# A change to a kernel

A Trainium2 kernel in Tile. Each change is traced through the code before it is run; then its result is given, and at the end why.

## The inputs

From the reference program:

~~~python
D_MODEL = 1024
BATCH = 1
SEQ = 1024
DEPTH = 2
GRID_W = 64
CTX_LEN = 256
N_EVEN = (DEPTH + 1) // 2
N_ODD = DEPTH // 2
D_FF = -(-8 * D_MODEL // (3 * 256)) * 256
RMS_EPS = 1e-6
FOURIER_CH = D_MODEL // 2
FOURIER_GROUPS = 4
FOURIER_GDIM = FOURIER_CH // FOURIER_GROUPS
HY_CH = D_MODEL - FOURIER_CH
HY_ORDER = 2
HY_SHORT = 3
HY_BANDS = 16
HY_EMB = 1 + 2 * HY_BANDS
HY_FILTER_HID = 64
HY_FAST_DECAY = 0.3
HY_SLOW_DECAY = 1.5
HY_DECAY_TARGET = 1e-2
AB_IN = FOURIER_CH + (HY_ORDER + 1) * HY_CH
NA_HEADS = 16
NA_HEAD_DIM = D_MODEL // NA_HEADS
NA_KH_MAX = 8
NA_KW = 16
NA_QCOLS = NA_KW
NA_KCOLS = 2 * NA_KW
kernel_name = "hybrid_fnet_hyena_natten_dit"
_drawn_inputs = setup_inputs
def setup_inputs(seed: int = 0) -> dict:
    key = jax.random.key(seed)
    ks = jax.random.split(key, 26)
    D = D_MODEL
    def nrm(k, shape, s):
        return jax.random.normal(k, shape, jnp.float32) * s
    return {
        "x": nrm(ks[0], (BATCH, SEQ, D), 1.0),
        "c": nrm(ks[1], (BATCH, D), 1.0),
        "ctx": nrm(ks[2], (BATCH, CTX_LEN, D), 1.0),
        "c_ctx": nrm(ks[3], (D,), 1.0),
        "ada_w": nrm(ks[4], (DEPTH, D, 6 * D), 0.5 * D ** -0.5),
        "ada_b": nrm(ks[5], (DEPTH, 6 * D), 0.02),
        "norm1_g": 1.0 + nrm(ks[6], (DEPTH, D), 0.02),
        "norm2_g": 1.0 + nrm(ks[7], (DEPTH, D), 0.02),
        "ffn_w_gate": nrm(ks[8], (DEPTH, D, D_FF), D ** -0.5),
        "ffn_w_up": nrm(ks[9], (DEPTH, D, D_FF), D ** -0.5),
        "ffn_w_down": nrm(ks[10], (DEPTH, D_FF, D), D_FF ** -0.5),
        "ab_w_in": nrm(ks[11], (N_EVEN, D, AB_IN), D ** -0.5),
        "ab_w_out": nrm(ks[12], (N_EVEN, FOURIER_CH + HY_CH, D), D ** -0.5),
        "hy_conv_w": nrm(ks[13], (N_EVEN, HY_SHORT, (HY_ORDER + 1) * HY_CH), HY_SHORT ** -0.5),
        "hy_conv_b": nrm(ks[14], (N_EVEN, (HY_ORDER + 1) * HY_CH), 0.02),
        "hy_f_w1": nrm(ks[15], (N_EVEN, HY_EMB, HY_FILTER_HID), HY_EMB ** -0.5),
        "hy_f_b1": nrm(ks[16], (N_EVEN, HY_FILTER_HID), 0.02),
        "hy_f_freq": 1.0 + nrm(ks[17], (N_EVEN, HY_FILTER_HID), 0.02),
        "hy_f_w2": nrm(ks[18], (N_EVEN, HY_FILTER_HID, HY_FILTER_HID), HY_FILTER_HID ** -0.5),
        "hy_f_b2": nrm(ks[19], (N_EVEN, HY_FILTER_HID), 0.02),
        "hy_f_w3": nrm(ks[20], (N_EVEN, HY_FILTER_HID, 2 * HY_ORDER * HY_CH), HY_FILTER_HID ** -0.5),
        "hy_bias": nrm(ks[21], (N_EVEN, HY_ORDER, HY_CH), 0.5),
        "na_w_qkv": nrm(ks[22], (N_ODD, D, 3 * D), D ** -0.5),
        "na_w_out": nrm(ks[23], (N_ODD, D, D), D ** -0.5),
        "na_rpb": nrm(ks[24], (N_ODD, NA_HEADS, 2 * NA_KH_MAX - 1, 2 * NA_KW - 1), 0.1),
        "final_g": 1.0 + nrm(ks[25], (D,), 0.02),
    }
def setup_inputs(seed=0):
    import zlib
    import numpy as np
    out = dict(_drawn_inputs(seed))
    spreads = {}
    factors = {'norm1_g': 8.0,
     'norm2_g': 6.653,
     'hy_conv_b': 8.0,
     'hy_f_w1': 3.333,
     'hy_f_b1': 8.0,
     'hy_f_freq': 8.0,
     'hy_f_w2': 2.947,
     'hy_f_b2': 8.0,
     'hy_f_w3': 3.165,
     'na_rpb': 8.0,
     'final_g': 2.813}
    for name, (base, spread) in spreads.items():
        noise = np.random.default_rng([zlib.crc32(name.encode()), seed]).standard_normal(out[name].shape)
        drawn = base * np.exp(spread * noise) if base else spread * noise
        out[name] = __import__('jax').numpy.asarray(drawn.astype(out[name].dtype))
    for name, factor in factors.items():
        out[name] = (out[name] * factor).astype(out[name].dtype)
    return out
~~~

## The kernel

This version passes the check below. Parts that the changes do not touch are left out, as marked.

~~~python
import math
from contextlib import ExitStack, nullcontext
import numpy as np
import concourse.bass as bass
import concourse.tile as tile
from concourse import mybir
from concourse.masks import make_identity
F32 = mybir.dt.float32
F32R = mybir.dt.float32r
F16 = mybir.dt.float16
AF = mybir.ActivationFunctionType
ALU = mybir.AluOpType
AX = mybir.AxisListType.X
MUL, ADD, SUB, MAX, MIN = ALU.mult, ALU.add, ALU.subtract, ALU.max, ALU.min
P = 128
D = 1024
KB = D // P
LAT = 1024
CTX = 256
NFB = 22
HC = 512
# ... lines 22 to 25 left out
OFF = {0: 0, 1: 512, 3: 512, 4: 768}
KSTART = (0, 8, 24, 32)
PAD_C, PAD_T, SHIFT = 72, 112, 16
BOPS = ("B11", "B21", "T2", "T1", "T3", "B22", "T4")
def _f32(a):
    return np.ascontiguousarray(a, dtype=np.float32)
# ... lines 32 to 42 left out
    st = (np.arange(n, dtype=f) * f(1.0 / (n - 1))).astype(f)
# ... lines 44 to 49 left out
def hyena_consts(L):
    f = np.float32
    H = L // 2
    nb = H // P
# ... lines 54 to 61 left out
    lo = math.log(1e-2) / 1.5
    hi = math.log(1e-2) / 0.3
# ... lines 64 to 71 left out
    ff = [np.cos(pi * ke * l / L), np.cos(pi * ko * l / L), np.sin(pi * ke * l / L), np.sin(pi * ko * l / L)]
    ff[3][0] = np.sin(pi * ko[0] / 2)
# ... lines 74 to 76 left out
    vf = [np.cos(pi * ke * n / L), np.cos(pi * ko * n / L), np.sin(pi * kes * n / L), np.sin(pi * ko * n / L)]
    sc = np.ones((1, H))
    sc[0, 0] = 0.5
    vi = [(vf[0] * sc).T, vf[1].T, (vf[2] * sc).T, vf[3].T]
    order = np.concatenate([np.arange(0, H, 2), np.arange(1, H, 2)])
    for i in (0, 2):
        ff[i], vf[i], vi[i] = ff[i][:, order], vf[i][:, order], vi[i][order]
# ... lines 84 to 94 left out
        for j, part in enumerate(_parts16(m)):
# ... lines 96 to 98 left out
    out = dict(za=z[ia].T, zb=z[ib].T, wa=wa, wb=wb, ff=fwd(ff, False))
    if nb == 1:
        out.update(vf=fwd(vf, True), vi=inv)
        return out
    Q = H // 2
    nq = nb // 2
# ... lines 105 to 126 stand in the diff
    nb = H // P
    sl = np.concatenate([np.arange(0, H, 2), np.arange(1, H, 2)])
    n = np.arange(H)[:, None].astype(np.float64)
    c = np.cos(2 * math.pi * n * sl[None, :] / L)
    s = np.sin(2 * math.pi * n * sl[None, :] / L)
    return sl, c, s, nb
def make_consts():
    out = {}
    hl, hc = hyena_consts(LAT), hyena_consts(CTX)
    z = np.zeros((66, 640), np.float32)
    z[:33, :512], z[:33, 512:] = hl["za"], hc["za"]
    z[33:, :512], z[33:, 512:] = hl["zb"], hc["zb"]
# ... lines 139 to 145 stand in the diff
    fc = np.zeros((2, 4, 2, P, 512), np.float32)
    for i, m in enumerate((c, s)):
        for j, part in enumerate(_hilo(m)):
            fc[i, :, j] = part.reshape(4, P, 512)
    out["fc_l"] = fc
    _, c, s, _ = fourier_consts(CTX)
# ... lines 152 to 158 left out
    cc = np.arange(P)[:, None] * np.arange(P)[None, :] * (2 * math.pi / P)
    for t, L in (("l", LAT), ("c", CTX)):
        g = np.concatenate([np.cos(cc), np.sin(cc)], axis=1) / math.sqrt(L * P)
        h, lo = _hilo(g)
# ... lines 163 to 169 left out
    mk = np.ones((P, 4), np.float32)
    mk[0, 0] = 0.0
# ... lines 172 to 179 left out
    def ap(self, part, b, pc):
        if pc > 2:
            return self.t[(part, b, 1)][:, (pc - 3) * 256:(pc - 2) * 256]
        return self.t[(part, b, pc)]
# ... lines 184 to 190 left out
class Builder:
    def __init__(self, ctx, tc, a, out, taps=None, stop=None):
# ... lines 193 to 199 left out
        self.pt = ent(tc.tile_pool(name="pt", bufs=6))
        self.pko = ent(tc.tile_pool(name="pk", bufs=4))
        self.pw = ent(tc.tile_pool(name="pw", bufs=2))
        self.pp = ent(tc.tile_pool(name="pp", bufs=6, space=bass.MemoryType.PSUM))
        self.pq = ent(tc.tile_pool(name="pq", bufs=2, space=bass.MemoryType.PSUM))
# ... lines 205 to 209 left out
        self.sq = {}
# ... lines 211 to 214 left out
    def nm(self, s):
        self.k += 1
        return f"{s}_{self.k}"
    def S4(self, dt=F32, w=1024):
        return self.p4.tile([P, w], dt, tag="s4", name=self.nm("s4"))
    def S2(self, dt=F32, w=512):
        return self.p2.tile([P, w], dt, tag="s2", name=self.nm("s2"))
    def G(self, dt=F32, w=512):
        return self.pg.tile([P, w], dt, tag="g", name=self.nm("g"))
    def T(self, dt=F32, w=512):
        self.tk = (getattr(self, "tk", 0) + 1) % 8
        if self.tk >= 6 and self.banks == 8 and not hasattr(self, "od"):
            return self.TK(dt, w)
        return self.pt.tile([P, w], dt, tag="t", name=self.nm("t"))
    def TK(self, dt=F32, w=512):
        return self.pko.tile([P, w], dt, tag="tk", name=self.nm("tk"))
    def PS(self):
        self.pk = (self.pk + 1) % self.banks
        return self.PQ() if self.pk >= 6 else self.pp.tile([P, 512], F32, tag="ps", name=self.nm("ps"))
    def PP(self):
        return self.pp.tile([P, 512], F32, tag="ps", name=self.nm("ps"))
    def PQ(self):
        return self.pq.tile([P, 512], F32, tag="pq", name=self.nm("pq"))
    def C(self, w, dt=F32, p=P):
        return self.cp.tile([p, w], dt, name=self.nm("c"), tag=self.nm("ct"))
    def DR(self, shape):
        return self.dr.tile(shape, F32, name=self.nm("d"), tag=self.nm("dt"))
    def ld(self, out, in_):
        self.last_ld = self.nc.sync.dma_start(out, in_).ins
# ... lines 244 to 248 left out
        if self.taps is not None and name in self.taps:
# ... lines 250 to 252 left out
    def mm(self, o, l, r, st, sp):
        self.nc.tensor.matmul(o, l, r, start=st, stop=sp)
    def split(self, src, hi, lo, pool=False):
        nc = self.nc
        self.last_hi = nc.scalar.copy(hi, src).ins
        eng = nc.gpsimd if pool else nc.vector
        self.last_lo = eng.tensor_tensor(lo, src, hi.bitcast(F32), SUB).ins
    def pair2(self, tags=("wh", "wl")):
        return [self.pw.tile([P, 1024], F32R, tag=g, name=self.nm(n)) for g, n in zip(tags, ("wh", "wl"))]
    def shifted(self, tag, name, w=1024):
        return self.pw.tile([P, 1056], F32R, tag=tag, name=self.nm(name))[:, SHIFT:SHIFT + w]
# ... lines 264 to 269 left out
    def weights(self, src, w=1024, cut=False, keep=None, wide=False, load=None):
        st = self.S4() if wide else self.pw.tile([P, 1024], F32, tag="ws", name=self.nm("ws"))
# ... lines 272 to 278 left out
    def mat(self, w, dt=F32R):
        self.mk ^= 1
        return self.pw.tile([P, w], dt, tag=("wh", "wl")[self.mk], name=self.nm("mat"))
    def cmat(self, w, src, view=None, small=False, shift=False):
        if small:
            st, m = self.S2(F16), self.S2(F32R, w)
            self.ld(view(st[:, :w]) if view else st[:, :w], src)
            self.nc.scalar.copy(m, st[:, :w])
            return m
        st = self.pw.tile([P, w], F16, tag="ws", name=self.nm("cs"))
        self.ld(view(st) if view else st, src)
        if shift:
            self.mk ^= 1
            m = self.shifted(("wh", "wl")[self.mk], "mat", w)
        else:
# ... lines 294 to 299 stand in the diff
        self.ldr(m, src)
        return m
    def lin(self, wh, wl, off, ks, x, pcs, view=lambda x: x):
        acc = {pc: self.PS() for pc in pcs}
        n = len(ks)
        for i, kb in enumerate(ks):
            sl = slice(off + i * P, off + (i + 1) * P)
# ... lines 307 to 313 left out
        for pc in (0, 1):
# ... lines 315 to 332 left out
        self.ident = self.C(P)
        make_identity(nc, self.ident)
        self.ones = self.C(P)
# ... lines 336 to 386 left out
        for nb in range(m * 8, m * 8 + 8):
# ... lines 388 to 403 left out
        sl = slice(m * 8, m * 8 + 8)
# ... lines 405 to 417 left out
        if pc not in self.sq:
# ... lines 419 to 422 left out
    def rms_begin(self, pc, accs=None, c0=0):
        nc = self.nc
        n = WID[pc] // P
        accs = accs or self.sq.pop(pc)
        ps = self.PS() if self.banks == 8 else self.PQ()
# ... lines 428 to 431 left out
        c = self.pt.tile([P, 16], F32, tag="st", name=self.nm("st"))
# ... lines 433 to 436 left out
    def rms_end(self, pc, c, copy=True):
# ... lines 438 to 442 left out
        ps = self.PS() if self.banks == 8 else self.PQ()
# ... lines 444 to 449 left out
        cs = [self.rms_begin(pc) for pc in pcs]
# ... lines 451 to 457 left out
        hi, lo = act.ap(0, b, pc), act.ap(1, b, pc)
# ... lines 459 to 461 left out
        for pc, r in zip(pcs, self.rms(pcs)):
            for b in range(KB):
                self.norm_block({b: h.ap(0, b, pc)}, b, pc, l, m, act, r)
    def filter_mlp(self):
# ... lines 466 to 468 left out
        w1 = self.T(F32, P)[:66]
        self.ld(w1, a["w1f"])
        w2 = self.T(F32, P)
# ... lines 472 to 493 left out
        for sq, c0, cw in (("l", 0, 512), ("c", 512, 128)):
            ta, tb = self.S2(F32R, cw), self.S2(F32R, cw)
            cs = slice(c0, c0 + cw)
            nc.scalar.copy(ta[0:64], x[0:64, cs])
            nc.vector.tensor_tensor(ta[64:128], x[0:64, cs], ta[0:64].bitcast(F32), SUB)
            nc.scalar.copy(tb[64:128], x[64:128, cs])
            nc.vector.tensor_tensor(tb[0:64], x[64:128, cs], tb[64:128].bitcast(F32), SUB)
            self.ta[sq], self.tb[sq] = ta, tb
        self.sgn = self.S2(F32R)
        self.ldr(self.sgn, a["sgn"][:, :512])
        self.alt = self.C(4, F32R)
# ... lines 505 to 510 stand in the diff
        nb = 4 if sq == "l" else 1
        w3, st = {}, {}
        for o in os:
            for j in (0, 1):
                st[(o, j)] = self.S2()
                self.ld(st[(o, j)], a["w3"][:, (2 * j + o) * HC:(2 * j + o + 1) * HC])
# ... lines 517 to 525 left out
        for b in range(nb):
            for s, lh in ((0, self.ta[sq]), (1, self.tb[sq])):
                w = self.S2()
                self.ld(w, a["win_" + sq][b, s])
                for o in os:
                    for eo in (0, 1):
# ... lines 532 to 535 left out
                        if sq == "l":
                            if s == 0:
                                raws[o][(b, eo)] = self.S4()
                            t = raws[o][(b, eo)][:, s * 512:(s + 1) * 512]
                        else:
                            t = self.S2()
                        nc.vector.tensor_tensor(t, ps, w, MUL)
# ... lines 543 to 549 stand in the diff
            for b in range(nb):
                t, x = acc if b == 0 else self.S4(), self.S4()
# ... lines 552 to 557 left out
            accs = [acc[:, :512], acc[:, 512:]]
        else:
            accs = [self.T(), self.T()]
            for s in (0, 1):
                x = self.T()
                nc.scalar.activation(accs[s], raw[(0, s, 0)], AF.Abs)
                nc.scalar.activation(x, raw[(0, s, 1)], AF.Abs)
                nc.vector.tensor_tensor(accs[s], accs[s], x, MAX)
        yield
        ps = self.PS()
# ... lines 568 to 597 stand in the diff
                    if b == 0 and i == 0:
                        nc.vector.scalar_tensor_tensor(t, r, m0, f0, op0=MUL, op1=ADD)
                    elif b == 0 and i == 1:
                        nc.vector.scalar_tensor_tensor(t, r, m1, f0, op0=MUL, op1=ADD)
                    elif b == 0 and i == 3:
                        nc.vector.scalar_tensor_tensor(t, f, m0, r, op0=MUL, op1=ADD)
                    else:
                        (nc.vector if sq == "l" else nc.gpsimd).tensor_tensor(t, f, r, ADD if i in (0, 3) else SUB)
                    xh, xl = self.S2(F32R), self.S2(F32R)
                    self.split(t, xh, xl)
                    yield xh, xl, (self.cast if sq == "l" else self.cmat)(2 * nb * P, a["ff_" + sq][i, b])
# ... lines 609 to 616 stand in the diff
                mts = (mt[:, :nb * P], mt[:, nb * P:])
                if i == 0:
                    for j, x in enumerate((xh, xl)):
                        self.mm(fpi[0:2, :], alt, x, b == 0 and j == 0, False)
# ... lines 621 to 626 stand in the diff
                    self.mm(accs[fb], mh, xl, False, False)
                    self.mm(accs[fb], ml, xh, False, b == nb - 1 and i != 0)
                if b < nb - 1:
                    yield
            if i == 0:
                for j in (0, 1):
                    self.mm(fpi[0:2, :], one, fh[j][0:1, :], False, j == 1)
                    for fb in range(nb):
# ... lines 635 to 642 stand in the diff
                self.ld(d[eo], t)
                if i == 0 and fb == 0:
                    nc.vector.tensor_copy(t[0:1, :], fpi[0:1, :])
                    self.ld(d[2], t)
            yield
        for _ in tot:
# ... lines 649 to 658 stand in the diff
            nc.scalar.activation(t[:, :w], acc[pc][:, :w], AF.Identity, scale=w1, bias=bb)
            nc.vector.scalar_tensor_tensor(t[:, 1:w], acc[pc][:, 0:w - 1], w0, t[:, 1:w], op0=MUL, op1=ADD)
            nc.vector.scalar_tensor_tensor(t[:, 0:w - 1], acc[pc][:, 1:w], w2, t[:, 0:w - 1], op0=MUL, op1=ADD)
        nc.vector.scalar_tensor_tensor(z[1][:, 0:1], acc[0][:, 511:512], w0, z[1][:, 0:1], op0=MUL, op1=ADD)
        nc.vector.scalar_tensor_tensor(z[0][:, 511:512], acc[1][:, 0:1], w2, z[0][:, 511:512], op0=MUL, op1=ADD)
        return z
    def in_proj(self, u, fill):
# ... lines 666 to 671 stand in the diff
        order = [0, 1, 2, 3, 4, 5, 6, 7, 8, 9, 12, 13, 14, 15, 10, 11]
        front = self.fourier_front()
        next(front)
        for nb in order:
            wh, wl = self.weights(a["w_in"][nb])
# ... lines 677 to 693 left out
            hb = nb - 4
# ... lines 695 to 699 left out
            else:
                cb = hb - 8
# ... lines 702 to 705 left out
                fr, gr = f[:, 256:][:, ::-1], g[:, 256:][:, ::-1]
                nc.vector.tensor_tensor(t[:, 0:256], f[:, :256], fr, ADD)
                nc.vector.tensor_tensor(t[:, 512:768], f[:, :256], fr, SUB)
                nc.gpsimd.tensor_tensor(t[:, 256:512], g[:, :256], gr, SUB)
                nc.gpsimd.tensor_tensor(t[:, 768:], g[:, :256], gr, ADD)
                self.ab["l"][cb] = t
                t = self.S2(F32, 256)
# ... lines 713 to 845 stand in the diff
        Y = self.Y[("c", o)]
        rn, kap = self.rn[("c", o)], self.kap[("c", o)]
        acc = [t[:, j:j + 256] for t in (self.PQ(), self.PQ()) for j in (0, 256)]
        mats = [(part, fi, i) for part, fams in ((0, (0, 3)), (1, (1, 2))) for fi, i in enumerate(fams)]
        ms = {}
        for part, fi, i in mats:
            ms[i] = self.cmat(512, a["vi_c"][0, i, :, 0:1], lambda t: t.rearrange("p (f c) -> p f c", c=512), False, True)
        for cb in range(4):
            for part, fi, i in mats:
                yh, yl = (q[:, cb * P:(cb + 1) * P] for q in Y[(0, i, 0) if i < 2 else (1, i - 2, 0)])
# ... lines 856 to 860 left out
        for cb in range(4):
            ab = self.ab["c"][cb]
            af, bf = ab[:, :hw], ab[:, H:]
            xt = self.S2(F32, 2 * hw)
# ... lines 865 to 888 left out
        rv = p1[:, 1:H][:, ::-1]
# ... lines 890 to 899 left out
        for src, w in ((pe, H), (po, H), (pm, P)):
# ... lines 901 to 906 left out
        for src, off, nbk in ((prs[0], 0, nb), (prs[1], 128, nb), (prs[2], 0, 1)):
# ... lines 908 to 933 left out
        ps = PS()
# ... lines 935 to 957 left out
    def fourier_out(self, oe, oo, raw, H, T):
        nc = self.nc
        L = 2 * H
# ... lines 961 to 972 left out
        mats, ops = {}, {}
# ... lines 974 to 1021 left out
        mats = {}
# ... lines 1023 to 1050 left out
        todo = [nb for pcs in groups for nb in range(KB)]
# ... lines 1052 to 1142 left out
        wh, wl = self.weights(src, wide=wide)
        return {"A11": (wh[:, :512], wl[:, :512]), "A12": (wh[:, 512:], wl[:, 512:])}
    def wino_weights(self, src, done=None, half=None):
        nc = self.nc
        st = []
# ... lines 1148 to 1155 left out
                st.append(self.pw.tile([P, 1024], F32, tag="ws", name=self.nm("ws")))
# ... lines 1157 to 1160 left out
            wh = self.pw.tile([P, 1024], F32R, tag="wh", name=self.nm("wh"))
            wl = self.pw.tile([P, 1024], F32R, tag="wl", name=self.nm("wl"))
# ... lines 1163 to 1190 left out
        def snap(ps, tile=tile):
# ... lines 1192 to 1198 left out
        pc = self.PS()
# ... lines 1200 to 1227 left out
    def ffn(self, l, u, h, hs, second, after, keep=None, begun={}):
# ... lines 1229 to 1246 left out
        todo = iter(())
# ... lines 1248 to 1328 left out
        def operands(asrc, bsrc, own):
            hi, lo = self.S4(F32R), self.S4(F32R)
            f = lo.bitcast(F32)
            if own:
                f = self.S4() if own == 1 else self.pw.tile([P, 1024], F32, tag="ws", name=self.nm("ws"))
            self.ld(f[:, :512], asrc)
            self.ld(f[:, 512:], bsrc)
            self.split(f, hi, lo)
            return hi, lo
# ... lines 1338 to 1387 left out
        for p, (ak, bk, r, pc, final) in enumerate(seq):
# ... lines 1389 to 1438 left out
                f = self.pw.tile([P, 1024], F32, tag="ws", name=self.nm("ws")) if kb % 3 < 2 else self.S4()
# ... lines 1440 to 1497 left out
        def lin(wh, wl, pc, acc, view=lambda x: x):
# ... lines 1499 to 1523 left out
        acc = {}
        wk = self.aw
        for pc in (0, 1, 2):
# ... lines 1527 to 1539 left out
        for pc in (0, 1):
# ... lines 1541 to 1573 left out
        ahead = 1
# ... lines 1575 to 1588 left out
        for _ in prep:
# ... lines 1590 to 1612 left out
        st = self.pt.tile([P, 16], F32, tag="st", name=self.nm("st"))
        cm, mx, nm, s1, s2, rv = (st[:, 2 * i:2 * i + 2] for i in range(6))
        nc.vector.tensor_reduce(cm, pctx.rearrange("p (i k) -> p i k", i=2), axis=AX, op=MAX)
        pc = self.T()
# ... lines 1617 to 1633 left out
        for k, src, n in turns:
# ... lines 1635 to 1673 left out
        ps = self.PS()
# ... lines 1675 to 1678 left out
        nc.vector.scalar_tensor_tensor(ol, ps, self.vsi, oh.bitcast(F32), op0=MUL, op1=SUB)
# ... lines 1680 to 1690 left out
        tiles = []
# ... lines 1692 to 1696 left out
    def run(self):
# ... lines 1698 to 1709 left out
        xs, rs = {}, {}
# ... lines 1711 to 1758 left out
        mlp, fr = self.filter_mlp(), self.filter_raw("l", raws["l"], (0,))
# ... lines 1760 to 1765 left out
        for _ in range(8):
# ... lines 1767 to 1769 left out
        for i, _ in enumerate(fr):
# ... lines 1771 to 1774 left out
        fr = self.filter_raw("l", raws["l"], (1,))
        for i, _ in enumerate(self.filter_spectrum("l", 0, raws["l"][0])):
# ... lines 1777 to 1790 left out
        for _ in filt:
            pass
        self.banks = 6
        self.Y = {}
        y = Act()
# ... lines 1796 to 1820 stand in the diff
        drain(fl)
        self.banks = 6
        for b in range(8):
            self.tap(f"yl{b}", y.ap(0, b, 0))
# ... lines 1825 to 1872 left out
        for i, _ in enumerate(self.values(u1)):
# ... lines 1874 to 1926 left out
        for i, _ in enumerate(first_part(1)):
# ... lines 1928 to 1934 left out
        drain(self.wino_pair(1, 0, 0, sums, self.G))
# ... lines 1936 to 1970 left out
def host_layout(i):
# ... lines 1972 to 1997 left out
    w1, w2 = f["hy_f_w1"][0], f["hy_f_w2"][0]
    z1 = np.zeros((66, P), np.float32)
    z1[:33, :64], z1[33:, 64:] = w1, w1
    z2 = np.zeros((P, P), np.float32)
    z2[:64, :64], z2[64:, 64:] = w2, w2
    o["w1f"], o["w2f"] = z1, z2
    o["mlpv"] = np.stack([np.tile(f[k][0], 2) for k in ("hy_f_b1", "hy_f_b2", "hy_f_freq")], axis=1)
    o["w3"] = np.concatenate([f["hy_f_w3"][0]] * 2, axis=0)
# ... lines 2006 to 2011 stand in the diff
        for r in range(8):
            row = 8 * hf + r
            rs = min(max(row - 4, 0), 8)
            for c in range(4):
                for w in range(16):
                    qc = 16 * c + w
                    ws = min(max(qc - 8, 0), 48)
                    for kr in range(rs, rs + 8):
                        c0 = (kr - 4 * hf) * 32 + ws - KSTART[c]
# ... lines 2021 to 2041 left out
~~~

## The check

Each version is built for the chip and then run in the instruction-level simulator with its race detector on. The run must end, and the outputs must be finite and agree with the reference within bounds. A version can fail by a data race, a semaphore race, a deadlock, NaN or inf, wrong values, a read of memory that it has not written, or a refusal by the build. The simulator fills memory that was never written with NaN and refuses most reads of bytes that still belong to an earlier tile. Tile gives a tile its slot at its first write; tiles of one tag take their slots in the order in which the code first writes them, while other ready work may be reordered; a deadlock over slots is found when the kernel is built.

## Change 1, to the kernel above

~~~diff
--- before.py
+++ after.py
@@ -105,22 +105,26 @@
     def halves(m, odd_first):
         p, q = (m[:Q] + m[::-1][:Q]) / 2, (m[:Q] - m[::-1][:Q]) / 2
         return np.concatenate([q, p] if odd_first else [p, q])
-    vfe = np.zeros((2, nb, P, 2, nq, P), np.float16)
-    vie = np.zeros((2, P, nb, 2, Q), np.float16)
-    vfo = np.zeros((2, nb, P, 2, nb, P), np.float16)
-    vio = np.zeros((2, P, nb, 2, H), np.float16)
+    vfe = np.zeros((nb, P, 2, 2, nq, P), np.float16)
+    vfo = np.zeros((nb, P, 2, 2, nb, P), np.float16)
+    vie = np.zeros((2, nb, P, 2, Q), np.float16)
+    vio = np.zeros((2, 2, nb, P, 2, Q), np.float16)
     for e in (0, 1):
         for j, part in enumerate(_parts16(vf[2 * e][:Q])):
-            vfe[e, :, :, j] = part.reshape(nq, P, nb, P).transpose(2, 1, 0, 3)
+            vfe[:, :, e, j] = part.reshape(nq, P, nb, P).transpose(2, 1, 0, 3)
         for j, part in enumerate(_parts16(vi[2 * e][:, :Q])):
-            vie[e, :, :, j] = part.reshape(nb, P, Q).transpose(1, 0, 2)
+            vie[e, :, :, j] = part.reshape(nb, P, Q)
         i, swap = (1, True) if e == 0 else (3, False)
         for j, part in enumerate(_parts16(halves(vf[i], swap))):
-            vfo[e, :, :, j] = part.reshape(nb, P, nb, P).transpose(2, 1, 0, 3)
+            vfo[:, :, e, j] = part.reshape(nb, P, nb, P).transpose(2, 1, 0, 3)
         for j, part in enumerate(_parts16(halves(vi[i].T, swap).T)):
-            vio[e, :, :, j] = part.reshape(nb, P, H).transpose(1, 0, 2)
-    out.update(vfe=vfe.reshape(2, nb, P, H), vfo=vfo.reshape(2, nb, P, 2 * H),
-               vie=vie.reshape(2, P, nb, H), vio=vio.reshape(2, P, nb, 2 * H))
+            vio[:, e, :, :, j] = part.reshape(nb, P, 2, Q).transpose(2, 0, 1, 3)
+    vie = vie.reshape(2, 2, nq, P, 2, Q).transpose(1, 3, 0, 2, 4, 5)
+    vio = vio[:, ::-1].transpose(0, 3, 1, 2, 4, 5)
+    out.update(vfe=vfe.reshape(nb, P, 2 * H), vfo=vfo.reshape(nb, P, 4 * H),
+               vke=vie.reshape(2, P, 4 * H), vko=vio.reshape(2, P, 8 * H))
+    for k, v in (("vje", vie), ("vjo", vio)):
+        out[k] = v.reshape(v.shape[:-1] + (2, P)).transpose(5, 0, 1, 2, 3, 4, 6).reshape(2, 2, P, -1)
     return out
 def fourier_consts(L):
     H = L // 2
@@ -139,7 +143,7 @@
     out["zf"] = z
     for t, h in (("l", hl), ("c", hc)):
         out["win_" + t] = np.stack([h["wa"], h["wb"]], axis=1)
-        for k in ("ff", "vf", "vi", "vfe", "vfo", "vie", "vio"):
+        for k in ("ff", "vf", "vi", "vfe", "vfo", "vke", "vko", "vje", "vjo"):
             if k in h:
                 out[k + "_" + t] = h[k]
     _, c, s, _ = fourier_consts(LAT)
@@ -294,6 +298,19 @@
             m = self.mat(w)
         self.nc.scalar.copy(m, st)
         return m
+    def cmat2(self, src, shift=False):
+        st = self.pw.tile([P, 2048], F16, tag="ws", name=self.nm("cs"))
+        self.ld(st, src)
+        out = []
+        for j in (0, 1):
+            if shift:
+                self.mk ^= 1
+                m = self.shifted(("wh", "wl")[self.mk], "mat")
+            else:
+                m = self.mat(1024)
+            self.nc.scalar.copy(m, st[:, j * 1024:j * 1024 + 1024])
+            out.append(m)
+        return out
     def cast(self, w, src):
         self.mj = (self.mj + 1) % 3
         m = self.pw.tile([P, w], F32R, tag=("wh", "wl", "ws")[self.mj], name=self.nm("mat"))
@@ -505,6 +522,7 @@
         self.ldr(self.alt, a["sgn"][:, 512:516])
         self.skip = self.C(8)
         self.ld(self.skip, a["skip"])
+        self.taps0 = {}
         self.frg, self.rn, self.kap = {}, {}, {}
     def filter_raw(self, sq, raws, os=(0, 1)):
         nc, a = self.nc, self.a
@@ -543,7 +561,7 @@
                         raws[o][(b, s, eo)] = t
                 yield
     def filter_sum(self, sq, o, raw):
-        nc = self.nc
+        nc, a = self.nc, self.a
         nb = 4 if sq == "l" else 1
         if sq == "l":
             acc = self.S4()
@@ -568,30 +586,45 @@
         for cb in range(4):
             for s in (0, 1):
                 self.mm(ps[:, cb * 2:cb * 2 + 1], accs[s][:, cb * P:(cb + 1) * P], self.ones[:, 0:1], s == 0, s == 1)
+        if sq == "l":
+            tp = self.PP()
+            for s in (0, 1):
+                self.mm(tp[0:1, :], self.ones[:, 0:1], accs[s], s == 0, s == 1)
+            sk = self.T()
+            self.ld(sk[0:1, :], a["skiprow"][o:o + 1])
+            nc.vector.tensor_tensor(sk[0:1, :], tp[0:1, :], sk[0:1, :], MUL)
+            self.taps0[o] = sk
         nrm, rn, kap = self.C(4), self.C(4), self.C(4)
         nc.vector.tensor_copy(nrm, ps[:, 0:8].rearrange("p (c t) -> p c t", t=2)[:, :, 0])
         nc.vector.tensor_scalar(nrm, nrm, 2.0 * nb * P, None, op0=MUL)
         nc.vector.reciprocal(rn, nrm)
-        nc.vector.scalar_tensor_tensor(kap, nrm, 0.25 if sq == "l" else 0.5, self.skip[:, o * 4:o * 4 + 4], op0=MUL, op1=MUL)
         self.rn[(sq, o)], self.kap[(sq, o)] = rn, kap
+        if sq == "c":
+            nc.vector.scalar_tensor_tensor(kap, nrm, 0.5, self.skip[:, o * 4:o * 4 + 4], op0=MUL, op1=MUL)
     def filter_spectrum(self, sq, o, raw):
         nc, a = self.nc, self.a
         nb = 4 if sq == "l" else 1
         tot = self.filter_sum(sq, o, raw)
         fe, fo, re = raw[(0, 0, 0)], raw[(0, 0, 1)], raw[(0, 1, 0)]
-        f0 = self.T()
-        nc.vector.tensor_copy(f0, fe)
-        nc.vector.tensor_tensor(f0[0:1, :], fe[0:1, :], fo[0:1, :], ADD)
-        nc.vector.tensor_scalar(f0[0:1, :], f0[0:1, :], 0.5, None, op0=MUL)
+        classes = (2, 3, 0, 1) if sq == "l" else (0, 1, 2, 3)
+        f0 = None
         fh = (self.S2(F32R), self.S2(F32R))
         nc.scalar.copy(fh[0][0:1, :], re[0:1, :])
         nc.vector.tensor_tensor(fh[1][0:1, :], re[0:1, :], fh[0][0:1, :].bitcast(F32), SUB)
         m0, m1 = self.mask[:, 0:1], self.mask[:, 1:2]
-        fpi = self.PS()
         alt, one = self.alt[:, 2:4], self.alt[0:1, 0:2]
         fr0 = self.S2()
         def operands():
-            for i in range(4):
+            for i in classes:
+                if i == 0:
+                    f0 = self.T()
+                    nc.vector.tensor_copy(f0, fe)
+                    nc.vector.tensor_tensor(f0[0:1, :], fe[0:1, :], fo[0:1, :], ADD)
+                    if sq == "l":
+                        nc.vector.scalar_tensor_tensor(f0[0:1, :], f0[0:1, :], 0.5, self.taps0[o][0:1, :],
+                                                       op0=MUL, op1=ADD)
+                    else:
+                        nc.vector.tensor_scalar(f0[0:1, :], f0[0:1, :], 0.5, None, op0=MUL)
                 for b in range(nb):
                     f, r = raw[(b, 0, i // 2)], raw[(b, 1, i // 2)]
                     t = self.T()
@@ -609,8 +642,10 @@
             yield None
         ops = operands()
         nxt = next(ops)
-        for i in (0, 1, 2, 3):
+        for i in classes:
             cls, eo = i % 2, i // 2
+            if i == 0:
+                fpi = self.PS()
             accs = [self.PS() for _ in range(nb)]
             for b in range(nb):
                 xh, xl, mt = nxt
@@ -621,6 +656,9 @@
                 nxt = next(ops)
                 if i >= 2:
                     next(tot, None)
+                    if sq == "l" and i == 3 and b == nb - 2:
+                        for _ in tot:
+                            pass
                 for fb in range(nb):
                     mh, ml = (mt[:, fb * P:(fb + 1) * P] for mt in mts)
                     self.mm(accs[fb], mh, xh, b == 0, False)
@@ -635,8 +673,8 @@
                         s0 = fb * P if sq == "l" else 192
                         self.mm(accs[fb], self.sgn[0:1, s0:s0 + P], fh[j][0:1, :], False, j == 1)
             for fb in range(nb):
-                if i < 2:
-                    self.frg[(sq, o, cls, fb)] = self.DR([3 if i == 0 and fb == 0 else 2, P, HC])
+                if (sq, o, cls, fb) not in self.frg:
+                    self.frg[(sq, o, cls, fb)] = self.DR([3 if cls == 0 and fb == 0 else 2, P, HC])
                 d = self.frg[(sq, o, cls, fb)]
                 t = fr0 if i == 0 and fb == 0 else self.S2()
                 nc.scalar.copy(t, accs[fb])
@@ -649,10 +687,10 @@
             pass
     def short_conv(self, acc, hb):
         nc = self.nc
-        cw = self.cw
-        w0, w1, w2, bb = (cw[:, i * 12 + hb:i * 12 + hb + 1] for i in range(4))
         z = {}
-        for pc in (0, 1, 2):
+        for pc in (2, 0, 1):
+            cw = self.cw if pc == 2 or hb >= 8 else self.cws
+            w0, w1, w2, bb = (cw[:, i * 12 + hb:i * 12 + hb + 1] for i in range(4))
             w = WID[pc]
             t = self.S2()
             z[pc] = t
@@ -666,6 +704,11 @@
         nc, a = self.nc, self.a
         self.cw = self.C(48)
         self.ld(self.cw, a["conv"])
+        self.cws = self.C(48)
+        for o in (0, 1):
+            for i in range(4):
+                sl = slice(i * 12 + o * 4, i * 12 + o * 4 + 4)
+                nc.vector.tensor_tensor(self.cws[:, sl], self.cw[:, sl], self.rn[("l", o)], MUL)
         self.pd = [self.DR([P, CTX]) for _ in range(4)]
         self.xd = [[self.DR([P, 1280]) for _ in range(4)] for _ in range(2)]
         self.ab = {"l": [None] * 4, "c": [None] * 4}
@@ -713,133 +756,223 @@
                 nc.vector.tensor_tensor(t[:, :128], z[2][:, :128], z[2][:, 128:256][:, ::-1], ADD)
                 nc.gpsimd.tensor_tensor(t[:, 128:], z[2][:, :128], z[2][:, 128:256][:, ::-1], SUB)
                 self.ab["c"][cb] = t
-    def hy_forward(self, sq, o):
+    def forward_c(self, o):
         nc, a = self.nc, self.a
-        PS, T = (self.PS, self.T) if sq == "l" else (self.PQ, self.T)
-        nb = 4 if sq == "l" else 1
-        ab = self.ab[sq]
+        ab = self.ab["c"]
         tr = []
-        for j in range(2 * nb):
-            ps = PS()
+        for j in (0, 1):
+            ps = self.PQ()
             for cb in range(4):
                 nc.tensor.transpose(ps[:, cb * P:(cb + 1) * P], ab[cb][:, j * P:(j + 1) * P], self.ident)
             hi, lo = self.S2(F32R), self.S2(F32R)
             self.split(ps, hi, lo)
             tr.append((hi, lo))
         yield
-        Y = self.Y[(sq, o)] = {}
-        def operands(i, fb):
-            if nb == 1:
-                return a["vf_c"][i, 0], tr[(i + i // 2) % 2:][:1]
-            if i % 2 == 0:
-                j = 2 * (fb // 2) + 2 * i
-                return a["vfe_l"][i // 2, fb], tr[j:j + 2]
-            return a["vfo_l"][i // 2, fb], tr[4:] if i == 1 else tr[:4]
-        for fb in range(nb):
-            for cls in (0, 1):
-                spec = []
-                for i in (cls, 2 + cls):
-                    src, xs = operands(i, fb)
-                    n = len(xs)
-                    H = n * P
-                    mt = self.cast(2 * H, src) if sq == "l" and o + fb == 0 else self.cmat(2 * H, src)
-                    mh, ml = mt[:, :H], mt[:, H:]
-                    ps = PS()
-                    for b, (xh, xl) in enumerate(xs):
-                        sl = slice(b * P, (b + 1) * P)
-                        self.mm(ps, mh[:, sl], xh, b == 0, False)
-                        self.mm(ps, mh[:, sl], xl, False, False)
-                        self.mm(ps, ml[:, sl], xh, False, b == n - 1)
-                    spec.append(ps)
-                d = self.frg[(sq, o, cls, fb)]
-                fr, g = self.TK(), self.TK()
-                self.ld(fr, d[0])
-                self.ld(g, d[1])
-                fr2 = fr
-                if cls == 0 and fb == 0:
-                    fr2 = self.S2()
-                    self.ld(fr2, d[2])
-                c, s = spec
-                for kind, (x0, x1, op) in enumerate((((c, fr), (s, g), SUB), ((c, g), (s, fr2), ADD))):
-                    t0, t1 = T(), T()
-                    nc.vector.tensor_tensor(t0, x0[0], x0[1], MUL)
-                    nc.vector.tensor_tensor(t1, x1[0], x1[1], MUL)
-                    nc.gpsimd.tensor_tensor(t0, t0, t1, op)
-                    if nb == 4:
-                        key = (kind, cls, fb // 2)
-                        if key not in Y:
-                            Y[key] = (self.S4(F32R), self.S4(F32R))
-                        hi, lo = (q[:, (fb % 2) * 512:(fb % 2) * 512 + 512] for q in Y[key])
-                    else:
-                        hi, lo = self.S2(F32R), self.S2(F32R)
-                        Y[(kind, cls, 0)] = (hi, lo)
-                    self.split(t0, hi, lo)
+        for cls in (0, 1):
+            spec = []
+            for i in (cls, 2 + cls):
+                xh, xl = tr[(i + i // 2) % 2]
+                mt = self.cmat(256, a["vf_c"][i, 0])
+                ps = self.PQ()
+                self.mm(ps, mt[:, :P], xh, True, False)
+                self.mm(ps, mt[:, :P], xl, False, False)
+                self.mm(ps, mt[:, P:], xh, False, True)
+                spec.append(ps)
+            self.combine("c", o, cls, 0, spec)
+            yield
+    def combine(self, sq, o, cls, fb, spec):
+        nc = self.nc
+        Y = self.Y.setdefault((sq, o), {})
+        d = self.frg[(sq, o, cls, fb)]
+        fr, g = self.TK(), self.TK()
+        self.ld(fr, d[0])
+        self.ld(g, d[1])
+        fr2 = fr
+        if cls == 0 and fb == 0:
+            fr2 = self.S2()
+            self.ld(fr2, d[2])
+        c, s = spec
+        for kind, (x0, x1, op) in enumerate((((c, fr), (s, g), SUB), ((c, g), (s, fr2), ADD))):
+            t0, t1 = self.T(), self.T()
+            nc.vector.tensor_tensor(t0, x0[0], x0[1], MUL)
+            nc.vector.tensor_tensor(t1, x1[0], x1[1], MUL)
+            nc.gpsimd.tensor_tensor(t0, t0, t1, op)
+            if sq == "l":
+                key = (kind, cls, fb // 2)
+                if key not in Y:
+                    Y[key] = (self.S4(F32R), self.S4(F32R))
+                hi, lo = (q[:, (fb % 2) * 512:(fb % 2) * 512 + 512] for q in Y[key])
+            else:
+                hi, lo = self.S2(F32R), self.S2(F32R)
+                Y[(kind, cls, 0)] = (hi, lo)
+            self.split(t0, hi, lo)
+    def turned(self):
+        nc = self.nc
+        self.tr = []
+        for j in range(8):
+            ps = self.PS()
+            for cb in range(4):
+                nc.tensor.transpose(ps[:, cb * P:(cb + 1) * P], self.ab["l"][cb][:, j * P:(j + 1) * P], self.ident)
+            hi, lo = self.S2(F32R), self.S2(F32R)
+            self.split(ps, hi, lo)
+            self.tr.append((hi, lo))
+            if j == 5:
+                self.xrow = [self.S4() for _ in range(4)]
+                self.xrev = []
+                for cb in range(4):
+                    x = self.xrow[cb]
+                    self.ld(x, self.xd[0][cb][:, :LAT])
+                    t = self.S2()
+                    nc.scalar.copy(t.rearrange("p (j c) -> p j c", c=256),
+                                   x.rearrange("p (j h c) -> p j h c", h=2, c=256)[:, :, 1, ::-1])
+                    self.xrev.append(t)
+            yield
+    def turn_x(self, k):
+        j, h = k // 4, k % 4
+        n0 = (j, j, 4 + j, 2 + j)[h]
+        ps = self.PQ()
+        for cb in range(4):
+            x = (self.xrev if h % 2 else self.xrow)[cb][:, n0 * P:n0 * P + P]
+            self.nc.tensor.transpose(ps[:, cb * P:(cb + 1) * P], x, self.ident)
+        t = self.S2()
+        self.nc.scalar.copy(t, ps)
+        self.xt[(j, h)] = t
+    def unit(self, o, fb, cls):
+        a = self.a
+        tr = self.tr
+        if cls == 0:
+            src = a["vfe_l"][fb]
+            mt = self.cast(1024, src) if o + fb == 0 else self.cmat(1024, src)
+            mats = [mt[:, :512], mt[:, 512:]]
+            q = 2 * (fb // 2)
+            xs = [range(q, q + 2), range(4 + q, 6 + q)]
+        else:
+            src = a["vfo_l"][fb]
+            mats = [self.cast(1024, src[:, j * 1024:j * 1024 + 1024]) for j in (0, 1)] if o + fb == 0 else self.cmat2(src)
+            xs = [range(4, 8), range(4)]
+        spec = [self.PS(), self.PS()]
+        n = len(xs[0])
+        H = n * P
+        for half in (0, 1):
+            for ps, mt, x in zip(spec, mats, xs):
+                for b in range(half, n, 2):
+                    sl, sk = slice(b * P, (b + 1) * P), slice(H + b * P, H + (b + 1) * P)
+                    xh, xl = tr[x[b]]
+                    self.mm(ps, mt[:, sl], xh, b == 0, False)
+                    self.mm(ps, mt[:, sl], xl, False, False)
+                    self.mm(ps, mt[:, sk], xh, False, b == n - 1)
+            yield
+        self.combine("l", o, cls, fb, spec)
+        yield
+    def y_of(self, o, i, f):
+        kind, cls = (0, i) if i < 2 else (1, i - 2)
+        return (q[:, (f % 2) * 512:(f % 2) * 512 + 512] for q in self.Y[("l", o)][(kind, cls, f // 2)])
+    def inverse_first(self, ahead):
+        nc, a = self.nc, self.a
+        V, G = nc.vector, nc.gpsimd
+        new = [None] * 8
+        for j in (0, 1):
+            c = []
+            for r in (0, 1):
+                A, B = self.PS(), self.PS()
+                E = self.cmat(1024, a["vje_l"][j, r])
+                O = self.cmat2(a["vjo_l"][j, r])
+                for acc, e, i, m in ((A, 0, 3, O[0]), (B, 1, 1, O[1])):
+                    todo = [(E[:, e * 512 + f * 256:e * 512 + f * 256 + 256], 2 * e, 2 * r + f) for f in (0, 1)]
+                    todo += [(m[:, f * 256:f * 256 + 256], i, f) for f in range(4)]
+                    for n, (w, fam, f) in enumerate(todo):
+                        yh, yl = self.y_of(0, fam, f)
+                        self.mm(acc, w[:, :P], yh, n == 0, False)
+                        self.mm(acc, w[:, :P], yl, False, False)
+                        self.mm(acc, w[:, P:], yh, False, n == 5)
+                    if e == 0:
+                        sa = self.TK()
+                        nc.scalar.copy(sa, A)
+                if j and r:
+                    next(ahead[0])
+                c.append((self.T(), self.T()))
+                V.tensor_tensor(c[r][0], sa, B, ADD)
+                V.tensor_tensor(c[r][1], sa, B, SUB)
                 yield
-    def hy_inverse(self, sq, o, y):
-        return self.inverse_l(o, y) if sq == "l" else self.inverse_c(o, y)
-    def inverse_l(self, o, y):
+            if j:
+                for g in ahead[1:]:
+                    next(g)
+            (c0, c1), (d0, d1) = c
+            w0, w1 = self.G(), self.G()
+            late = V if j else G
+            V.tensor_tensor(w0, c0, d0, ADD)
+            V.tensor_tensor(d0, c0, d0, SUB)
+            G.tensor_tensor(w1, c1, d1, ADD)
+            G.tensor_tensor(d1, c1, d1, SUB)
+            for eng, k, w in ((V, 0, w0), (V, 2, d0), (late, 3, w1), (late, 1, d1)):
+                eng.tensor_tensor(w, w, self.xt[(j, k)], MUL)
+            V.tensor_tensor(c0, w0, d0, ADD)
+            V.tensor_tensor(w0, w0, d0, SUB)
+            late.tensor_tensor(c1, w1, d1, ADD)
+            late.tensor_tensor(w1, w1, d1, SUB)
+            p, q = self.TK(), self.TK()
+            for k, (dst, x, y, op) in enumerate(((p, c0, c1, ADD), (c0, c0, c1, SUB), (q, w0, w1, ADD), (w0, w0, w1, SUB))):
+                V.tensor_tensor(dst, x, y, op)
+                hi, lo = self.S2(F32R), self.S2(F32R)
+                self.split(dst, hi, lo)
+                new[(0, 4, 2, 6)[k] + j] = (hi, lo)
+            self.tr = new
+            yield
+    def inverse_last(self, y):
         nc, a = self.nc, self.a
-        Y = self.Y[("l", o)]
-        rn, kap = self.rn[("l", o)], self.kap[("l", o)]
-        def add(acc, i, f, c0, w, m, first, last):
-            kind, cls = (0, i) if i < 2 else (1, i - 2)
-            yh, yl = (q[:, (f % 2) * 512 + cs:(f % 2) * 512 + cs + P] for q in Y[(kind, cls, f // 2)])
-            for k, (x, z) in enumerate(((yh, m[:, :w]), (yh, m[:, w:]), (yl, m[:, :w]))):
-                nc.tensor.matmul(acc[:, c0:c0 + w], x, z, start=first and k == 0, stop=last and k == 2,
-                                 skip_group_check=True)
+        C, x = [], []
         for r in (0, 1):
-            cbs = (2 * r, 2 * r + 1)
-            xt = {}
-            for part, e, i in ((0, 0, 3), (1, 2, 1)):
-                acc = {cb: self.PS() for cb in cbs}
-                for half in (0, 1):
-                    m = self.cmat(1024, a["vie_l"][e // 2, :, 2 * half:2 * half + 2],
-                                  lambda t: t.rearrange("p (f c) -> p f c", c=512), False, True)
-                    for cb in cbs:
-                        cs = cb * P
-                        for f in (0, 1):
-                            add(acc[cb], e, 2 * half + f, 256 * half, 256, m[:, f * 512:f * 512 + 512],
-                                half == 0 and f == 0, False)
-                    yield
-                for f in range(4):
-                    m = self.cmat(1024, a["vio_l"][i // 2, :, f])
-                    for cb in cbs:
-                        cs = cb * P
-                        add(acc[cb], i, f, 0, 512, m, False, f == 3)
-                    if part == 0 and f < 2:
-                        cb = cbs[f]
-                        xt[cb] = self.S2(), self.S2()
-                        src = self.xd[o][cb][:, :LAT].rearrange("p (j h c) -> p h j c", h=2, c=256)
-                        for h in (0, 1):
-                            self.ld(xt[cb][h].rearrange("p (j c) -> p j c", c=256), src[:, h])
-                    yield
-                for cb in cbs:
-                    t = self.ab["l"][cb][:, part * 512:part * 512 + 512]
-                    nc.vector.scalar_tensor_tensor(t, t, kap[:, cb:cb + 1], acc[cb], op0=MUL, op1=ADD)
-            for cb in cbs:
-                ab = self.ab["l"][cb]
-                c, w = (self.T(), self.T()), (self.S2(), self.S2())
-                nc.vector.tensor_tensor(c[0], ab[:, :512], ab[:, 512:], ADD)
-                nc.vector.tensor_tensor(c[1], ab[:, :512], ab[:, 512:], SUB)
-                for h in (0, 1):
-                    eng = nc.gpsimd if h or r == 0 else nc.vector
-                    for k, op in ((0, ADD), (1, SUB)):
-                        eng.tensor_tensor(w[h][:, k * 256:k * 256 + 256], c[h][:, :256], c[h][:, 256:], op)
-                    x = xt[cb][h][:, ::-1] if h else xt[cb][h]
-                    nc.vector.scalar_tensor_tensor(w[h], w[h], rn[:, cb:cb + 1], x, op0=MUL, op1=MUL)
-                if o == 0:
-                    for h in (0, 1):
-                        eng = nc.gpsimd if h or r == 0 else nc.vector
-                        for k, op in ((0, ADD), (1, SUB)):
-                            eng.tensor_tensor(c[h][:, k * 256:k * 256 + 256], w[h][:, :256], w[h][:, 256:], op)
-                    nc.vector.tensor_tensor(ab[:, :512], c[0], c[1], ADD)
-                    nc.vector.tensor_tensor(ab[:, 512:], c[0], c[1], SUB)
+            acc = [self.PS() for _ in range(4)]
+            first = set()
+            def product(cb, m, e, i, f):
+                yh, yl = (q[:, cb * P:cb * P + P] for q in self.y_of(1, i, f))
+                d = acc[cb][:, e * 256:e * 256 + 256]
+                for k, (s, w) in enumerate(((yh, m[:, :256]), (yh, m[:, 256:]), (yl, m[:, :256]))):
+                    nc.tensor.matmul(d, s, w, start=cb not in first, stop=e == 1 and i == 1 and f == 3 and k == 2,
+                                     skip_group_check=True)
+                    first.add(cb)
+            ms = self.cmat2(a["vke_l"][r], True)
+            for e, m in enumerate(ms):
+                for cb in range(4):
+                    for f in (0, 1):
+                        product(cb, m[:, f * 512:f * 512 + 512], e, 2 * e, 2 * r + f)
+            yield
+            ms = self.cmat2(a["vko_l"][r, :, :2048], True)
+            for h, m in enumerate(ms):
+                for cb in range(4):
+                    for f in (0, 1):
+                        product(cb, m[:, f * 512:f * 512 + 512], 0, 3, 2 * h + f)
+            yield
+            ms = self.cmat2(a["vko_l"][r, :, 2048:], True)
+            sa = [self.TK(), self.TK()]
+            sa = [t[:, i:i + 256] for t in sa for i in (0, 256)]
+            for cb in range(4):
+                nc.scalar.copy(sa[cb], acc[cb][:, :256])
+                for h, m in enumerate(ms):
+                    for f in (0, 1):
+                        product(cb, m[:, f * 512:f * 512 + 512], 1, 1, 2 * h + f)
+            if r == 0:
+                for cb in range(4):
+                    x.append(self.S4())
+                    self.ld(x[cb], self.xd[1][cb][:, :LAT])
+            yield
+            for cb in range(4):
+                A, B = sa[cb], acc[cb][:, 256:]
+                t = self.G() if r == 0 else self.T()
+                nc.vector.tensor_tensor(t[:, :256], A, B, ADD)
+                rv = t[:, 256:][:, ::-1]
+                if r == 0:
+                    nc.vector.tensor_tensor(rv, A, B, SUB)
+                    C.append(t)
                     continue
-                for h, k, pc in ((0, 0, 0), (1, 1, 0), (0, 1, 1), (1, 0, 1)):
-                    hi, lo = (y.ap(p, 4 + cb, pc)[:, h * 256:h * 256 + 256] for p in (0, 1))
-                    if h:
-                        hi, lo = hi[:, ::-1], lo[:, ::-1]
-                    self.split(w[h][:, k * 256:k * 256 + 256], hi, lo)
+                nc.vector.tensor_tensor(rv, B, A, SUB)
+                v = self.T(), C[cb]
+                nc.vector.tensor_tensor(v[0], C[cb], t, ADD)
+                nc.gpsimd.tensor_tensor(v[1], C[cb], t, SUB)
+                for pc in (0, 1):
+                    nc.vector.tensor_tensor(v[pc], v[pc], x[cb][:, pc * 512:pc * 512 + 512], MUL)
+                    self.split(v[pc], y.ap(0, 4 + cb, pc), y.ap(1, 4 + cb, pc))
+                yield
     def inverse_c(self, o, y):
         nc, a = self.nc, self.a
         H, hw = P, P
@@ -1796,25 +1929,39 @@
         def ctx_chain():
             y.t.update(self.new_act(pcs=(2,), blocks=range(4)).t)
             yield from self.fourier_c(y)
-            yield from self.hy_forward("c", 0)
-            yield from self.hy_inverse("c", 0, None)
+            yield from self.forward_c(0)
+            yield from self.inverse_c(0, None)
             y.t.update(self.new_act(pcs=(2,), blocks=range(4, 8)).t)
-            yield from self.hy_forward("c", 1)
-            yield from self.hy_inverse("c", 1, y)
+            yield from self.forward_c(1)
+            yield from self.inverse_c(1, y)
         cc = ctx_chain()
         def every(g, n):
             for i, _ in enumerate(g):
                 if i % n == n - 1:
                     next(cc, None)
-        every(self.hy_forward("l", 0), 99)
-        every(self.hy_inverse("l", 0, None), 3)
-        every(self.hy_forward("l", 1), 2)
+        self.xt = {}
+        for _ in self.turned():
+            pass
+        for k in range(8):
+            for _ in self.unit(0, k // 2, k % 2):
+                pass
+            self.turn_x(k)
+        units = [self.unit(1, k // 2, k % 2) for k in range(8)]
+        for _ in self.inverse_first(units[:3]):
+            next(cc, None)
+        for k, g in enumerate(units):
+            for _ in g:
+                pass
+            if k + 3 < 8:
+                next(units[k + 3])
+            if k % 2:
+                next(cc, None)
         y.t.update(self.new_act(pcs=(0, 1), wide=False, blocks=range(4, 8)).t)
         fl = self.fourier_l(y)
-        for i, _ in enumerate(self.hy_inverse("l", 1, y)):
-            if i % 3 == 2:
+        for i, _ in enumerate(self.inverse_last(y)):
+            if i % 2 == 0:
                 next(cc, None)
-            if i in (6, 18):
+            if i in (2, 6):
                 next(fl)
         drain(cc)
         self.banks = 8
@@ -2006,6 +2153,7 @@
     cw = np.concatenate([f["hy_conv_w"][0], f["hy_conv_b"]], axis=0)
     o["conv"] = cw.reshape(4, 12, P).transpose(2, 0, 1).reshape(P, 48)
     o["skip"] = f["hy_bias"][0].reshape(8, P).T
+    o["skiprow"] = f["hy_bias"][0].reshape(2, HC)
     rpb = f["na_rpb"][0]
     bias = np.full((16, 2, 4, P, 384), NEG, np.float32)
     for hf in range(2):
~~~

### Trace

1. Hunks, in order.
- Constants: `vfe`/`vfo` repacked; `vke`/`vko` and `vje`/`vjo` replace `vie`/`vio`.
- `cmat2`: one F16 stage (tag `ws`), two F32R tiles (`wh`/`wl`).
- `filter_sum`: PSUM `tp`, row tile `sk`, `taps0`; `kap` for ctx only.
- `filter_spectrum`: class order 2,3,0,1 for `l`; `f0` and `fpi` made later.
- `short_conv`/`in_proj`: gate weights `cws` scaled by `rn`.
- `forward_c`, `combine`, `turned`, `turn_x`, `unit`, `inverse_first`, `inverse_last` replace the old forward and `inverse_l`.
- `run`: new interleaving; host: `skiprow`.

2. Constant shapes. `vie` becomes (r,P,e,f,hl,256). `vke[r]` is 2·2·2·256 = 2048 columns, and `vje[j,r]` is 2·2·2·128 = 1024. `vio[:, ::-1]` puts family 3 at index 0 and family 1 at index 1; `vjo[j,r]` is 2·4·2·128 = 2048 and `vko[r]` 4096. In `inverse_first`, `O[0]` goes with fam 3 and `O[1]` with fam 1. The slices `e*512+f*256` and `f*256` hit hi, then lo. `vfo[fb]` is 2048 with e=0 as family 1, using `range(4, 8)`, which is the old `tr[4:]`. All agree.

3. `cmat2`: 2048 F16 is 4096 bytes, equal to the existing `[P, 1024]` F32 `ws` tile. The outputs are no larger than existing `wh`/`wl` tiles, so tag sizes do not grow.

4. Is `taps0[o]` set before `operands` reads it? Operands run one block ahead. At i=3, b=1 the sixth `next(tot, None)` already runs `filter_sum` to its end, which sets `taps0`; at b=2, `nxt = next(ops)` produces (3,3), and `for _ in tot` finds nothing left. At b=3, `next(ops)` enters i=0 and reads it. `f0` is now a local of the generator, assigned at i=0 and used at i=0 and then at i=1, b=0. Class 1 follows class 0 in both orders, so this closes.

5. Do `ps` and `tp` fit beside class 3's four open `accs`? At most 4+1+1 = 6 `ps` slots, and both extras are evacuated without needing `accs`. `sk` writes and reads only row 0. The `tp` product reads SBUF and VectorE multiplies one PSUM input with one SBUF input. The Trainium skill's PSUM page allows a VectorE instruction one PSUM tensor input, so it is legal.

6. Skip scale. Formerly `t*kap + acc` with kap = 0.25·1024·tot·skip, then two unfolding levels giving 4×, then `rn` = 1/(1024·tot): net skip·x. Now tap 0 gains tot·skip; the unnormalised inverse carries 1024, and `rn` removes 1024·tot: net skip. The old 0.25 and ctx 0.5 fit two levels and one level. `(fe+fo)/2` is lag zero, so the tap lands in the right row.

7. `rn` moved into the gates. For hb<8 the latent pieces use `cws`, whose columns i·12+o·4..+4 cover weights and bias. The loop order (2,0,1) leaves pc=1's scaled `w0`, `w2` for the two boundary fixes. Ctx and hb≥8 keep `cw`. Is `rn[("l", 1)]` written before `in_proj`? The lines that start the second latent filter are left out, so no fault can be shown.

8. `frg`: class i=2 with fb=0 has cls 0, so the first allocation already has 3 planes; `d[2]` is written at i=0. The slot of `fr0` begins at its write.

9. `inverse_first` algebra. c[r] = A±B; w0=c0+d0, d0=c0−d0, w1=c1+d1, d1=c1−d1. Old gates: w0 with x[0:256], d0 with x[512:768], w1 with x[1023..768], d1 with x[511..256]. `turn_x` takes blocks j, 4+j from `xrow` and 2+j (h=3), j (h=1) from `xrev`, whose first half is x[511..256] and second x[1023..768]. The loop pairs keys 0,2,3,1 with w0,d0,w1,d1: equal. The stored indices (0,4,2,6)+j match the old `ab` blocks.

10. Do ahead units read `new` entries not yet made? `self.tr = new` is set at j=0, and the unit keeps the same list. `next(ahead[0])` at j=1, r=1 runs half 0: indices 0 and 4. Unit 1 reads 4,6 and 0,2; unit 2 reads 0,4. All have even j and exist. The odd ones are read in half 1, after j=1 fills them. Start falls at b=0, stop at b=n−1 in half 1. Closed.

11. Slots with three units open: PSUM 2+2+2 = 6 of `ps`; A and B have emitted readers independent of the units. Matrices: 1+2+1 = 4, alternating, so both `wh` and both `wl` are full at the last `next(cc)`. The first ctx matrix there must wait for unit 0's or unit 1's second half, the second for unit 1's or unit 2's. Those halves and their `combine` need no new `wh`/`wl`, and ready work may pass the waiting copy; unit 3's matrices come later. No cycle closes.

12. S4: o=0 holds 16 `Y` plus 4 `xrow`, matching old 16 plus 4 `ab`. For o=1, 16 plus 4 `x`. During ahead halves no `combine` runs, so the two `Y` sets do not interlock. S2 holds tr 16, `xt` 8, `xrev` 4 and ctx tiles; its slot count is left out.

13. `inverse_last`: `start=cb not in first` clears each bank once; columns 256: then find clear bits and overwrite, the first idiom on the skill's PSUM page. ACT copies columns :256 while PE later writes 256: of that bank; Tile serialises same-bank accesses by two engines, and that page allows a synchronised mid-group read. Columns: v0 = C+t gives x[0:256] and reversed c1h0−c1h1, as the old (1,1,0); v1 = C−t gives (0,1,1) and (1,0,1). Signs hold through `B, A, SUB`. `C[cb]` is overwritten after v0 reads it, and Tile tracks that.

14. `C` holds four G tiles and `fl` starts at i=2 with four accumulators open. Pool `pg`'s size and the body of `fourier_l` are left out. Accumulator readers do not depend on `fl` through any printed line. Yields number 10, so i=2 and i=6 both occur.

15. Weighing: index and scale checks agree, and no printed access lacks its writer. The riskiest new access is the ahead units' read of `new`, closed by the even-index half-0 loop `range(half, n, 2)`. Residual risk is slot pressure in S2/G and the hidden order of filters against `in_proj`. The forecast is a pass.

Verdict before the run: it passes the check (chance of passing: 73 in 100).

### Result

The version passed the check. It also gave the right result on a Trainium2 chip.

## Why change 1 passed

A near version deadlocked:

~~~text
DeadlockException: Deadlock detected!
Tile pq_805_2702 (needed by I-2703, InstMatmult from kernel.py::258) is waiting for a slot of tag 'pq' of pool 'pq' (bufs=2); all of that tag's slots are held by pq_769_2528, pq_770_2529.
Tile mat_854_2982 (needed by I-2983, InstTensorCopy from kernel.py::299) is waiting for a slot of tag 'wl' of pool 'pw' (bufs=2); all of that tag's slots are held by wl_811_2733, wl_842_2886.
Tile ws_879_3055 (needed by I-3058, InstDMACopy from kernel.py::247) is waiting for a slot of tag 'ws' of pool 'pw' (bufs=2); all of that tag's slots are held by cs_853_2980, cs_860_2994.
[cut]
~~~

From that version to this one:

~~~diff
--- before.py
+++ after.py
@@ -588,5 +588,5 @@
                 self.mm(ps[:, cb * 2:cb * 2 + 1], accs[s][:, cb * P:(cb + 1) * P], self.ones[:, 0:1], s == 0, s == 1)
         if sq == "l":
-            tp = self.PS()
+            tp = self.PP()
             for s in (0, 1):
                 self.mm(tp[0:1, :], self.ones[:, 0:1], accs[s], s == 0, s == 1)
~~~

The place most easily broken is the extra PSUM tile in `filter_sum`. `PS()` does `self.pk = (self.pk + 1) % self.banks` and hands out `pq` when `self.pk >= 6`; that pool has `bufs=2` against six for `ps`. `tp = self.PP()` takes a `ps` slot and leaves `self.pk` alone, so the bank sequence of every later `PS()` is not moved by the new tile.

The near version differs only in `tp = self.PS()`. Each latent `filter_sum` then adds one step to the rotation, and where `self.banks` is 8 some tiles change between `ps` and `pq`. Its message shows that pool stuck: `pq_805_2702` waits while `pq_769_2528` and `pq_770_2529` hold both slots, with `wl` and `ws` also full. The single differing line makes this cause firm. Which code owns `pq_805_2702` is not named. It is written through `self.mm`, so it may be `tp` itself or a later tile moved onto `pq`; the `cs`/`mat` names beside held `wl` weights likely point to `in_proj` with ctx filter work between.

In `filter_sum`, `tp` is read by the VectorE multiply into `sk`, which needs none of the open `accs`, so its `ps` slot can be released. The rule, one slot per live tile of a tag, comes from the code's pools and the message.

The trace in hindsight. Step 5 came closest to the deciding line: it bounded `tp`, `ps` and four `accs` at six `ps` slots and noted that the extras are evacuated without `accs`. It omitted that `PP()` leaves `self.pk` still and that `PS()` can land on `pq`, so the risk shown by the near version was closed only in part. The recounts in steps 2, 10, 11 and 14 hold: 2048, 1024 and 4096 columns, even indices first, four matrices, ten yields. Steps 7, 12 and 14 rested on left-out lines: where the second latent filter starts, the S2 count, the G pool and `fourier_l`. The pass settles those doubts for this version, on the chip as well.

To carry over. When a change adds a PSUM tile through a rotating allocator, check whether the call advances the shared counter and which later tiles then move to the smaller pool, besides counting the tiles live at that spot.
